# A change to a kernel

A Trainium2 kernel in raw Bass. Each change is traced through the code before it is run; then its result is given, and at the end why.

## The inputs

From the reference program:

~~~python
D_MODEL = 1024
BATCH = 1
SEQ = 256
DEPTH = 1
DEC_BATCH = 8
DEC_SEQ = 1
PAST_LEN = 2048
PAGE_SIZE = 128
HEAD_DIM = 64
N_HEADS = D_MODEL // HEAD_DIM
H_SB = N_HEADS // 2
H_DIL = N_HEADS - H_SB
D_SB = H_SB * HEAD_DIM
D_DIL = H_DIL * HEAD_DIM
ROT_DIM = HEAD_DIM // 4
ROPE_THETA = 500000.0
DILATED_PATTERNS = ((128, 1), (512, 4), (2048, 16))
WIN_MAX = max(w for w, _ in DILATED_PATTERNS)
Q_BLOCK = 128
SB_BIAS_INIT = -6.0
PEER_HEADS = 8
PEER_N_KEYS = 128
PEER_N_EXPERTS = PEER_N_KEYS * PEER_N_KEYS
PEER_D_KEY = 256
PEER_TOPK = 16
TOK_BLOCK = 128
NORM_EPS = 1e-6
kernel_name = "hymba_stickbreak_dilated_peer_step"
_drawn_inputs = setup_inputs
def setup_inputs(seed: int = 0) -> dict:
    key = jax.random.key(seed)
    ks = jax.random.split(key, 24)
    n_pages = PAST_LEN // PAGE_SIZE
    n_used = DEC_BATCH * n_pages
    n_phys = n_used + max(1, n_used // 4)
    buf = min(WIN_MAX, PAST_LEN)
    d_in = 3 * D_SB + 3 * D_DIL
    def nrm(k, shape, scale=1.0):
        return scale * jax.random.normal(k, shape, jnp.float32)
    page_table = jax.random.permutation(ks[0], n_phys)[:n_used].reshape(DEC_BATCH, n_pages).astype(jnp.int32)
    return {
        "x_prompt": nrm(ks[1], (BATCH, SEQ, D_MODEL)),
        "x_sample": nrm(ks[2], (DEC_BATCH, DEC_SEQ, D_MODEL)),
        "cache_sb_k": nrm(ks[3], (DEPTH, n_phys, PAGE_SIZE, H_SB, HEAD_DIM)),
        "cache_sb_v": nrm(ks[4], (DEPTH, n_phys, PAGE_SIZE, H_SB, HEAD_DIM)),
        "cache_dil_k": nrm(ks[5], (DEPTH, DEC_BATCH, buf, H_DIL, HEAD_DIM)),
        "cache_dil_v": nrm(ks[6], (DEPTH, DEC_BATCH, buf, H_DIL, HEAD_DIM)),
        "page_table": page_table,
        "c_prompt": nrm(ks[7], (BATCH, D_MODEL)),
        "c_sample": nrm(ks[8], (DEC_BATCH, D_MODEL)),
        "w_ada": nrm(ks[9], (DEPTH, D_MODEL, 6 * D_MODEL), 0.5 * D_MODEL ** -0.5),
        "b_ada": nrm(ks[10], (DEPTH, 6 * D_MODEL), 0.02),
        "norm_mix": 1.0 + nrm(ks[11], (DEPTH, D_MODEL), 0.02),
        "w_in": nrm(ks[12], (DEPTH, D_MODEL, d_in), D_MODEL ** -0.5),
        "sb_bias": SB_BIAS_INIT + nrm(ks[22], (DEPTH, H_SB), 0.1),
        "norm_out_sb": 1.0 + nrm(ks[13], (DEPTH, D_SB), 0.02),
        "norm_out_dil": 1.0 + nrm(ks[14], (DEPTH, D_DIL), 0.02),
        "w_out": nrm(ks[15], (DEPTH, D_MODEL, D_MODEL), D_MODEL ** -0.5),
        "norm_ffn": 1.0 + nrm(ks[16], (DEPTH, D_MODEL), 0.02),
        "w_peer_q": nrm(ks[17], (DEPTH, D_MODEL, PEER_HEADS * PEER_D_KEY), D_MODEL ** -0.5),
        "peer_sub_keys": nrm(ks[18], (DEPTH, PEER_HEADS, 2, PEER_N_KEYS, PEER_D_KEY // 2), (PEER_D_KEY // 2) ** -0.5),
        "peer_u": nrm(ks[19], (DEPTH, PEER_N_EXPERTS, D_MODEL), D_MODEL ** -0.5),
        "peer_v": nrm(ks[20], (DEPTH, PEER_N_EXPERTS, D_MODEL), PEER_HEADS ** -0.5),
        "norm_final": 1.0 + nrm(ks[21], (D_MODEL,), 0.02),
    }
def setup_inputs(seed=0):
    import zlib
    import numpy as np
    out = dict(_drawn_inputs(seed))
    spreads = {}
    factors = {'norm_mix': 2.949,
     'norm_out_sb': 8.0,
     'norm_out_dil': 8.0,
     'norm_ffn': 7.263,
     'norm_final': 2.753}
    for name, (base, spread) in spreads.items():
        noise = np.random.default_rng([zlib.crc32(name.encode()), seed]).standard_normal(out[name].shape)
        drawn = base * np.exp(spread * noise) if base else spread * noise
        out[name] = __import__('jax').numpy.asarray(drawn.astype(out[name].dtype))
    for name, factor in factors.items():
        out[name] = (out[name] * factor).astype(out[name].dtype)
    return out
~~~

## The kernel

This version passes the check below. Parts that the changes do not touch are left out, as marked.

~~~python
from contextlib import ExitStack
import numpy as np
import concourse.bass as bass
from concourse import mybir
F32 = mybir.dt.float32
I32 = mybir.dt.int32
U32 = mybir.dt.uint32
ALU = mybir.AluOpType
ACT = mybir.ActivationFunctionType
AX = mybir.AxisListType.X
P = 128
D = 1024
KC = D // P
SEQ = 256
NB = 8
NTOK = SEQ + NB
HD = 64
NH = 8
DG = NH * HD
NPG = 16
# ... lines 21 to 23 left out
ADA_CH, QKV_CH, OUT_CH, PQ_CH = 6 * D // WC, 6 * DG // WC, D // WC, 2 * D // WC
QA, KA, VA, QB_, KB_, VB_ = (DG * n for n in range(6))
CHUNKS = ADA_CH + QKV_CH + OUT_CH + PQ_CH
KVP = 2
KVS = 4
CPB = NPG // KVP
TOPK = 16
NKEY = 128
NSLOT = 8
# ... lines 33 to 38 stand in the diff
SCALE = HD ** -0.5
LOWEST = -3.0e38
MASKED = -1.0e30
# ... lines 42 to 48 stand in the diff
def constants():
    c = np.zeros((P, NCONST), np.float32)
    def put(name, a):
        at, n = _CONST[name]
        c[:a.shape[0], at:at + n] = a.reshape(a.shape[0], n)
    p, f = np.arange(P)[:, None], np.arange(P)[None, :]
    put("ident", (p == f).astype(np.float32))
    put("tri", (p >= f).astype(np.float32))
    put("ones", np.ones((P, P), np.float32))
    put("later", (p < f).astype(np.float32))
    def count(d):
        d = np.asarray(d)
        return sum(((d >= 0) & (d <= w) & (d % s == 0)).astype(np.float32) for w, s in ((128, 1), (512, 4), (2048, 16)))
    cnt = np.concatenate([count(p - f), count(P + p - f), count(p - f)], 1)
    put("cnt", cnt)
    put("dbias", np.where(cnt > 0, 0.0, MASKED).astype(np.float32))
    far = np.full(P, -1)
    mid, long = far.copy(), far.copy()
    mid[:DIL_ROWS] = 512 - 4 * np.arange(DIL_ROWS)
    mid[DIL_ROWS] = 0
    long[:DIL_ROWS] = 2048 - 16 * np.arange(DIL_ROWS)
    scnt = np.tile(count(np.concatenate([P - np.arange(P), mid, long])), (NB * NH, 1))
    put("scnt", scnt)
    put("sbias", np.where(scnt > 0, 0.0, MASKED).astype(np.float32))
    inv = np.float32(500000.0) ** (-np.arange(8, dtype=np.float32) / np.float32(8))
    pos = np.concatenate([np.arange(SEQ), np.full(P, PAST)]).astype(np.float32)
    ang = (pos[:, None] * inv[None, :]).astype(np.float32)
    rope = np.concatenate([np.cos(ang), np.sin(ang)], 1).reshape(3, P, 16).transpose(1, 0, 2)
# ... lines 77 to 84 stand in the diff
    def __init__(self, sem, base=0):
        self.sem, self.base, self.n = sem, base, 0
    def inc(self, instruction):
        instruction.then_inc(self.sem, 1)
# ... lines 89 to 93 left out
def build(nc, A):
    ctx = ExitStack()
    with ctx:
        def sb(name, shape, dt=F32):
            return ctx.enter_context(nc.sbuf_tensor(name, shape, dt))
        def sem(name):
            return ctx.enter_context(nc.semaphore(name))
        const = sb("const", [P, NCONST])
        def cst(name):
            at, n = _CONST[name]
            return const[:, at:at + n]
        ident, tri, ones, later = cst("ident"), cst("tri"), cst("ones"), cst("later")
        m_rows = sb("m_rows", [9, 4, D])
        m_all = sb("m_all", [P, 4, D])
        x = sb("x", [P, 3, D])
        H = sb("H", [P, 3, D])
        HT = sb("HT", [P, KC * NTOK])
        QKV = sb("QKV", [P, 3, 6 * DG])
        R = sb("R", [P, NSLOT, 2 * D])
        Z = sb("Z", [P, 3, NPG * NB * NH])
        nffn = sb("nffn", [9, D])
        b24 = sb("b24", [ADA_CH, WC])
        zd = sb("zd", [P, 3, NB * NH])
        zrow = sb("zrow", [NB * NH, 384])
        pd = sb("pd", [P, 3, NB * NH])
        cT = sb("cT", [P, KC, 9])
        bsel = sb("bsel", [ADA_CH, 2, 9])
        sbb = sb("sbb", [P, NH])
        gcol = sb("gcol", [P, KC])
        pages = sb("pages", [1, NB * NPG], I32)
        stat = sb("stat", [P, 32])
        ast = sb("ast", [P, 2, NPG, NH])
        selst = sb("selst", [NH, 2, NB])
        msk = sb("msk", [NH, DG])
# ... lines 128 to 133 stand in the diff
        wgt = sb("wgt", [P, TOPK])
        diag = sb("diag", [P, 4, P])
        hT = HT[:, :].rearrange("p (c n) -> p c n", c=KC)
        Rf = R[:, :, :].rearrange("p s n -> p (s n)")
        W = [R[:, s, :].rearrange("p (c n) -> p c n", c=KC) for s in range(WSLOTS)]
# ... lines 139 to 141 left out
        DK = [m_flat[:, s * 3 * DG:(s + 1) * 3 * DG].rearrange("p (g n) -> p g n", g=3) for s in range(2)]
        DV = [R[:, 6 + s, 0:3 * DG].rearrange("p (g n) -> p g n", g=3) for s in range(2)]
        subk = R[:, WSLOTS, :].rearrange("p (g n) -> p g n", g=16)
        QB = Rf[:, 6 * 2048:8 * 2048].rearrange("p (b n) -> p b n", b=NB)
        z4 = Z[:, 0, :].rearrange("p (g b h) -> p g b h", g=NPG, b=NB)
        z1, zt, zl = Z[:, 0, :], Z[:, 1, :], Z[:, 2, :]
        cwork = [Z[0:9, n, :] for n in range(3)]
        Hf = H[:, :, :].rearrange("p t n -> p (t n)")
        aw = [Hf[:, n * 768:(n + 1) * 768].rearrange("p (j n) -> p j n", j=2) for n in range(3)]
        stq = Hf[:, 2304:2560].rearrange("p (t n) -> p t n", t=2)
        stk = Hf[:, 2560:2816].rearrange("p (t n) -> p t n", t=2)
        qk = HT[:, 0:512]
        pT = HT[:, 512:1280].rearrange("p (j n) -> p j n", j=2)
        Qf = QKV[:, :, :].rearrange("p t n -> p (t n)")
# ... lines 156 to 162 stand in the diff
        tsm = tw[:, 1536:2048]
        tv = [tsm[:, 0:16], tsm[:, 16:32]]
        tif = [tsm[:, 32:48], tsm[:, 48:64]]
        cv, ctop_d, ctop_e = tsm[:, 64:80], tsm[:, 80:96], tsm[:, 96:112]
        eidf, row_f, col_f, e1f, e2f = (tsm[:, 112 + 16 * n:128 + 16 * n] for n in range(5))
        tst = tsm[:, 200:204]
        tiu = [sb("tiu0", [P, TOPK], U32), sb("tiu1", [P, TOPK], U32)]
        ciu = sb("ciu", [P, TOPK], U32)
        cint = sb("cint", [P, 2, TOPK], U32)
        ps = ctx.enter_context(nc.psum_tensor("ps", [P, 8, 512], F32))
        names = """c9_in c_in x_in small_in w_used sel_ready ada_mm ada_ev bc_mm bc_ev cs_ready cT_mm cT_ev m1_ready
          h_ssq h_rt h_ready hT_mm hT_ev qkv_ev qb_mm qb_ev k_used rot_done new_out kv_out z_l z_abs z_suf
          z_s z_e zz_a dk_used qd_mm qd_ev dT_mm dm_ready de_ready dp_ready dU_mm pd_ev rots st_ready t_mm t_ev
# ... lines 176 to 182 stand in the diff
        k_ready = [sem(f"k_ready{n}") for n in range(KVS)]
        v_ready = [sem(f"v_ready{n}") for n in range(KVS)]
        dk_ready = [sem(f"dk_ready{n}") for n in range(2)]
        dv_ready = [sem(f"dv_ready{n}") for n in range(2)]
# ... lines 187 to 189 left out
        DILS = ((0, P, bass.ds(PAST - P, P)), (1, DIL_ROWS, bass.ds(PAST - 512, DIL_ROWS, step=4)),
                (2, DIL_ROWS, bass.ds(0, DIL_ROWS, step=16)))
# ... lines 192 to 199 left out
        def window_rows(eng, to, b, slot, src, new, ready):
            rows = src[bass.ds(b, 1), :].rearrange("a (r n) -> (a r) n", n=DG)
            for g, n, sel in DILS:
                eng.dma_start(to[slot][0:n, g, :], rows[sel, :]).then_inc(ready[slot], 16)
            eng.dma_start(to[slot][DIL_ROWS:DIL_ROWS + 1, 1, :],
                          new[bass.ds(b, 1), (PAST - 1) * DG:]).then_inc(ready[slot], 16)
        @block.sync
        def _(sp):
            sp.dma_start(cwork[0], A["c9"]).then_inc(s["c9_in"], 16)
            sp.dma_start(const[:, :], A["consts"]).then_inc(s["c_in"], 16)
            sp.dma_start(cwork[2], A["norm_mix"].to_broadcast([9, D])).then_inc(s["c_in"], 16)
            sp.dma_start(b24[:, :], A["b_ada"]).then_inc(s["c_in"], 16)
            for t in range(3):
                sp.dma_start(x[0:TP[t], t, :], A["x"][t * P:t * P + TP[t], :]).then_inc(s["x_in"], 16)
            sp.dma_start(nffn[:, :], A["norm_ffn"].to_broadcast([9, D])).then_inc(s["small_in"], 16)
            sp.dma_start(sbb[:, :], A["sb_bias"].to_broadcast([P, NH])).then_inc(s["small_in"], 16)
            sp.dma_start(gcol[:, :], A["g_out"]).then_inc(s["small_in"], 16)
            sp.dma_start(pages[:, :], A["pages"]).then_inc(s["small_in"], 16)
            sp.wait_ge(s["small_in"], 64)
            def page_chunk(b, c, cache, ready, waits):
                for sm, v in waits:
                    sp.wait_ge(sm, v)
                for g in range(KVP):
                    page = sp.value_load(pages[0:1, bass.ds(b * NPG + c * KVP + g, 1)], min_val=0, max_val=cache.shape[0] - 1)
                    sp.dma_start(KV[c % KVS][:, g, :],
                                 cache[bass.ds(page, 1)].rearrange("a p n -> (a p) n")).then_inc(ready[c % KVS], 16)
# ... lines 226 to 248 left out
            for name, col in (("sb_k", KA), ("sb_v", VA), ("dil_k", KB_), ("dil_v", VB_)):
                for t in range(2):
                    sp.dma_start(A[name + "_p"][t * P:(t + 1) * P, :], QKV[:, t, col:col + DG]).then_inc(s["kv_out"], 16)
            for name, col in (("sb_k_n", KA), ("sb_v_n", VA)):
                sp.dma_start(A[name], QKV[0:NB, 2, col:col + DG]).then_inc(s["kv_out"], 16)
# ... lines 254 to 277 left out
            sp.dma_start(subk, A["subk"].rearrange("p (g n) -> p g n", g=16)).then_inc(s["subk_in"], 16)
# ... lines 279 to 281 left out
            sp.dma_start(m_all[:, SHIFT2, :], A["norm_final"].to_broadcast([P, D])).then_inc(s["fin_in"], 16)
            for n, (t, dst) in enumerate(((0, A["y_p"][0:P, :]), (1, A["y_p"][P:SEQ, :]), (2, A["y_s"]))):
                sp.wait_ge(s["y_ready"], n + 1)
                sp.dma_start(dst, H[0:TP[t], t, :]).then_inc(s["y_out"], 16)
# ... lines 286 to 288 left out
            sp.wait_ge(s["y_out"], 48)
        @block.gpsimd
        def _(pool):
            for k in range(WSLOTS):
                pool.dma_start(R[:, k, :], A["wts"][k]).then_inc(w_ready[k], 16)
# ... lines 294 to 302 left out
            for t in range(3):
# ... lines 304 to 311 left out
                for out, a, b in ((rot[0], x1, cos), (rot[1], x2, sin), (rot[2], x2, cos), (rot[3], x1, sin)):
                    last = pool.tensor_tensor(out, a, b, ALU.mult)
# ... lines 314 to 316 left out
                pool.tensor_tensor(x2, rot[2], rot[3], ALU.add).then_inc(s["rot_done"], 1)
            pool.wait_ge(s["rot_done"], 6)
            pool.dma_start(A["dil_k_s"][:, (PAST - 1) * DG:], QKV[0:NB, 2, KB_:KB_ + DG]).then_inc(s["new_out"], 16)
            pool.dma_start(A["dil_v_s"][:, (PAST - 1) * DG:], QKV[0:NB, 2, VB_:VB_ + DG]).then_inc(s["new_out"], 16)
# ... lines 321 to 323 left out
            for b in range(2):
                window_rows(pool, DK, b, b, A["dil_k"], A["dil_k_s"], dk_ready)
            weight_rounds(9, 10)
            with pool.Fori(1, NB // 2) as i:
                for j in range(2):
                    pool.wait_ge(s["dk_used"], i * 2 + (j - 1))
                    window_rows(pool, DK, i * 2 + j, j, A["dil_k"], A["dil_k_s"], dk_ready)
            weight_rounds(10, CHUNKS // WSLOTS)
            def head_rows(i, par, first):
                pool.wait_ge(s["top_done"], i + 1)
                pool.tensor_copy(idst[:, par, :], idx[:, bass.ds(i, 1), :].rearrange("p a n -> p (a n)")
                                 ).then_inc(s["id_st"], 1)
                wait_apart(pool, s["id_st"], i + 1)
                for k in range(TOPK):
                    if first and row_slot(k) < WSLOTS:
                        pool.wait_ge(s["w_used"], CHUNKS - WSLOTS + row_slot(k) + 1)
                    elif first and row_slot(k) == WSLOTS:
                        pool.wait_ge(s["score_mm"], UNITS)
                    if not (first and k < NSLOT):
                        wait_apart(pool, s["e_used"], i * TOPK + (k - NSLOT + 1))
                    pool.indirect_dma_start(
                        out=R[:, row_slot(k), :], out_offset=None, in_=A["uv"],
                        in_offset=bass.IndirectOffsetOnAxis(ap=idst[:, par, k:k + 1], axis=0),
                    ).then_inc(e_ready[k % NSLOT], 16)
            head_rows(0, 0, True)
            head_rows(1, 1, False)
# ... lines 350 to 363 stand in the diff
            def w_round(r, k):
                pe.wait_ge(w_ready[k], r * 16 + 16)
            pe.wait_ge(s["c_in"], 48)
            pe.wait_ge(s["cs_ready"], 1)
# ... lines 368 to 379 left out
            def spread_rows(order, n, banks, mm, ev):
                for m, slot in enumerate(q for q in order for _ in range(2)):
                    if m >= len(banks):
                        pe.wait_ge(ev, n + m - len(banks) + 1)
                    pe.matmul(ps[:, banks[m % len(banks)], :], ident[0:9, 8:9].to_broadcast([9, P]),
                              m_rows[:, slot, (m % 2) * 512:(m % 2 + 1) * 512], start=True, stop=True).then_inc(mm, 1)
            def turn_tile(n0, t, banks, ready, mm):
                pe.wait_ge(ready, n0 + t + 1)
                if t < 2:
                    for half, bank in enumerate(banks):
                        for c in range(4):
                            last = pe.transpose(ps[:, bank, c * P:(c + 1) * P],
                                                H[:, t, (4 * half + c) * P:(4 * half + c + 1) * P], ident)
                        last.then_inc(mm, 1)
                else:
                    for c in range(KC):
                        last = pe.transpose(ps[:, banks[0], c * NB:(c + 1) * NB], H[0:NB, t, c * P:(c + 1) * P],
# ... lines 397 to 599 left out
            def query_group(r, k, j, first):
# ... lines 601 to 605 left out
                for c in range(KC):
                    last = pe.matmul(ps[:, j, 0:NTOK], W[k][:, c, j * P:(j + 1) * P], hT[:, c, :],
                                     start=(c == 0), stop=(c == KC - 1))
                last.then_inc(s["w_used"] if j else s["pq_mm"], 1)
            def score_group(r, k, j, first):
# ... lines 611 to 614 left out
                for t in range(2):
                    last = pe.matmul(ps[:, 2 + j, t * P:(t + 1) * P], eq[:, j, t * P:(t + 1) * P],
                                     subk[:, bass.ds(m, 1), :].rearrange("p a n -> p (a n)"), start=True, stop=True)
# ... lines 618 to 624 left out
            pq_round(0, True)
            with pe.Fori(1, 2) as r:
                pq_round(r, False)
            pe.wait_ge(s["pq_ev"], 16)
# ... lines 629 to 639 stand in the diff
                for q in range(2):
                    pe.matmul(ps[:, banks + q, :], zeroP, H[:, t, q * 512:(q + 1) * 512], start=True, stop=False,
                              skip_group_check=True)
                with pe.Fori(0, NH) as h:
                    for k in range(TOPK):
                        pe.wait_ge(s["diag_done"], h * TOPK + (t * 128 + k + 1))
                        for q in range(2):
                            last = pe.matmul(ps[:, banks + q, :], diag[:, k % 4, :],
                                             R[:, row_slot(k), D + q * 512:D + (q + 1) * 512],
                                             start=False, stop=False, skip_group_check=True)
                        last.then_inc(s["e_used"], 1)
            zeroP = tw[:, 2048:2048 + P]
            pe.wait_ge(s["z_v"], 1)
            experts(0, 4)
# ... lines 654 to 665 stand in the diff
            act.wait_ge(s["c9_in"], 16)
            act.activation(cwork[1], cwork[0], ACT.Exp, scale=-1.0).then_inc(s["act"], 1)
            act.wait_ge(s["cT_mm"], 1)
            act.activation(cT[:, :, :], ps[:, 7, 0:72].rearrange("p (c n) -> p c n", c=KC), ACT.Copy
                           ).then_inc(s["cT_ev"], 1)
            def stage_sel(a, k):
                act.activation(bsel[:, k % 2, :], ident[0:ADA_CH, bass.ds(a, 1)].to_broadcast([ADA_CH, 9]), ACT.Copy
                               ).then_inc(s["sel_ready"], 1)
            def ada_ev(r, sel, k, slot, bank):
                a = (r + sel) * WSLOTS + k
                act.wait_ge(s["ada_mm"], a + 1)
                act.activation(m_rows[:, bass.ds(slot, 1), k * WC:(k + 1) * WC].rearrange("p a n -> p (a n)"),
                               ps[0:9, bank + k % 2, 0:WC], ACT.Copy).then_inc(s["ada_ev"], 1)
# ... lines 679 to 686 left out
            def spread_ev(order, n, banks, mm, ev):
                for m, slot in enumerate(q for q in order for _ in range(2)):
                    act.wait_ge(mm, n + m + 1)
                    act.activation(m_all[:, slot, (m % 2) * 512:(m % 2 + 1) * 512], ps[:, banks[m % len(banks)], :],
                                   ACT.Copy).then_inc(ev, 1)
            spread_ev((SHIFT1, SCALE1), 0, (4, 5, 6, 7), s["bc_mm"], s["bc_ev"])
            def turn_ev(n0, mm, ev):
                for n in range(5):
                    act.wait_ge(mm, n0 + n + 1)
                    if n < 4:
                        t, half = divmod(n, 2)
                        act.activation(hT[:, 4 * half:4 * half + 4, t * P:(t + 1) * P],
                                       ps[:, n, :].rearrange("p (c n) -> p c n", c=4), ACT.Copy).then_inc(ev, 1)
                    else:
                        act.activation(hT[:, :, SEQ:NTOK], ps[:, 4, 0:64].rearrange("p (c n) -> p c n", c=KC), ACT.Copy
# ... lines 702 to 712 left out
            def queries_ev(mm, ev):
                for b in range(NB):
                    act.wait_ge(mm, b + 1)
                    act.activation(QB[:, b, :], ps[:, 4 + b % 4, :], ACT.Copy).then_inc(ev, 1)
# ... lines 717 to 720 left out
            def stage_pair(g, colq, colk):
                act.activation(stq, QKV[:, 0:2, bass.ds(colq + g * P, P)], ACT.Copy)
                act.activation(stk, QKV[:, 0:2, bass.ds(colk + g * P, P)], ACT.Copy).then_inc(s["st_ready"], 1)
            def turned_pair(i):
                act.wait_ge(s["t_mm"], i + 1)
                act.activation(qk, ps[:, 0, :], ACT.Copy).then_inc(s["t_ev"], 1)
# ... lines 727 to 750 left out
            def stage_b(i, j, first, src, ready, used):
# ... lines 752 to 754 left out
                act.activation(selst[:, j, :], cst("unit8")[0:NH, bass.ds(i * NB, NB)], ACT.Copy).then_inc(ready, 1)
# ... lines 756 to 763 left out
            def dilated_turned(g):
                act.wait_ge(s["d_tr"], g + 1)
                act.activation(pT, ps[:, 1:3, 0:384], ACT.Copy).then_inc(s["d_pT"], 1)
# ... lines 767 to 794 left out
            act.activation(zrow[:, :], zrow[:, :], ACT.Exp, bias=stat[0:64, 9:10], scale=SCALE).then_inc(s["de_ready"], 1)
            stage_b(NB - 1, 1, False, zsrc, s["ast_ready"], s["oA_mm"])
            act.wait_ge(s["dU_mm"], 1)
            act.activation(pd[:, :, :], ps[:, 2, 0:192].rearrange("p (g n) -> p g n", g=3), ACT.Copy).then_inc(s["pd_ev"], 1)
            act.wait_ge(s["ff_ready"], 1)
            act.activation(stat[:, 4:8], stat[:, 10:14], ACT.Sqrt).then_inc(s["f_rt"], 1)
# ... lines 801 to 808 left out
            act.wait_ge(s["ff_ready"], 2)
            act.activation(stat[0:NB, 8:10], stat[0:NB, 14:16], ACT.Sqrt).then_inc(s["f_rt"], 1)
            spread_ev((SHIFT2, SCALE2, GATE2), 2, (4, 5, 6, 7), s["bc2_mm"], s["bc2_ev"])
# ... lines 812 to 814 left out
            def pq_ev(r, k, first):
                for j in range(2):
                    m = r * 8 + (2 * k + j)
                    if j == 0:
                        act.wait_ge(s["pq_mm"], r * 4 + (k + 1))
                    else:
# ... lines 821 to 828 stand in the diff
                    h = r * 4 + k
                    act.wait_ge(s["score_mm"], m + 1)
                    act.activation(S[:, bass.ds(h, 2, step=NH), j, :],
                                   ps[:, 2 + j, 0:256].rearrange("p (t n) -> p t n", t=2), ACT.Copy
# ... lines 833 to 839 left out
                if k == 2:
                    top_exp(0)
            for k in range(WSLOTS):
                pq_ev(1, k, False)
# ... lines 844 to 860 stand in the diff
                    for q in range(2):
                        last = act.activation(wgt[:, k + q:k + q + 1], gel[:, k + q:k + q + 1], ACT.Copy,
                                              scale=gst[:, k + q:k + q + 1])
                    last.then_inc(s["w_done"], 1)
                    act.wait_ge(s["w_done"], i * (TOPK // 2) + (k // 2 + 1))
# ... lines 866 to 877 stand in the diff
                    if top is not None and k == 13:
                        top_exp(top)
            def final_root(t):
                act.wait_ge(s["ff_ready"], t + 3)
                act.activation(stat[0:TP[t], 17:18], stat[0:TP[t], 16:17], ACT.Sqrt).then_inc(s["f_rt"], 1)
# ... lines 883 to 889 left out
            head_weights(2 * NH, decode=True)
# ... lines 891 to 893 left out
        def _(dve):
            ch = Count(s["dve"])
            def step(ins):
                ch.inc(ins)
                ch.wait(dve)
            dve.wait_ge(s["act"], 1)
            dve.wait_ge(s["c9_in"], 16)
            step(dve.tensor_scalar(cwork[1], cwork[1], 1.0, None, ALU.add))
            step(dve.reciprocal(cwork[1], cwork[1]))
            dve.tensor_tensor(cwork[0], cwork[0], cwork[1], ALU.mult).then_inc(s["cs_ready"], 1)
            def sums(n):
                for t in range(3):
                    last = dve.tensor_tensor_reduce(H[0:TP[t], t, :], x[0:TP[t], t, :], x[0:TP[t], t, :], 1.0, 0.0,
                                                    ALU.mult, ALU.add, stat[0:TP[t], t:t + 1])
                step(last)
                dve.tensor_scalar(stat[:, 0:3], stat[:, 0:3], 1.0 / D, EPS, ALU.mult, ALU.add).then_inc(s["h_ssq"], 1)
                dve.wait_ge(s["h_rt"], n)
                step(dve.reciprocal(stat[:, 0:3], stat[:, 4:7]))
            def modulate(scale, shift):
                for t in range(3):
# ... lines 914 to 916 left out
                    dve.tensor_tensor(H[0:n, t, :], H[0:n, t, :], b, ALU.add).then_inc(s["h_ready"], 1)
# ... lines 918 to 928 left out
            def page_scores(b, chunks):
                kc = Count(s["kst"], b * CPB + chunks[0])
                for c in chunks:
# ... lines 932 to 936 left out
                    dve.tensor_reduce(z4[:, c * KVP:(c + 1) * KVP, bass.ds(b, 1), :].rearrange("p g a h -> p g (a h)"),
                                      kv.rearrange("p g (h d) -> p g h d", h=NH), AX, ALU.add).then_inc(s["k_used"], 1)
# ... lines 939 to 944 left out
            with dve.Fori(0, NH // 2) as g:
                dve.wait_ge(s["sc_mm"], g + 1)
                for j in range(2):
                    dve.tensor_scalar(aw[0][:, j, :], ps[:, 1 + j, 0:384], SCALE, sbb[:, bass.ds(g * 2 + j, 1)],
                                      ALU.mult, ALU.add).then_inc(s["s_l"], 1)
# ... lines 950 to 955 left out
                dve.tensor_tensor(both(aw[1]), both(aw[1]), lat, ALU.mult).then_inc(s["s_L"], 1)
# ... lines 957 to 963 left out
                dve.tensor_tensor(both(aw[2]), both(aw[2]), lat, ALU.mult).then_inc(s["s_am"], 1)
# ... lines 965 to 968 left out
            def dilated_max(g):
# ... lines 970 to 980 left out
                dve.tensor_scalar(stat[:, 20:24], stat[:, 24:28], -SCALE, None, ALU.mult).then_inc(s["d_zm"], 1)
# ... lines 982 to 999 left out
            def window_scores(g, j):
# ... lines 1001 to 1005 left out
                dve.tensor_reduce(zd[:, :, bass.ds(g * (2 * NH) + j * NH, NH)],
                                  kv.rearrange("p g (h d) -> p g h d", h=NH), AX, ALU.add).then_inc(s["dk_used"], 1)
            dve.wait_ge(s["k_used"], NB * CPB)
            zv = z1.rearrange("p (n h) -> p n h", h=NH)
            dve.scalar_tensor_tensor(zv, zv, SCALE, sbb[:, :].rearrange("p (a h) -> p a h", a=1).to_broadcast([P, P, NH]),
                                     ALU.mult, ALU.add).then_inc(s["z_l"], 1)
# ... lines 1012 to 1016 left out
            for g in range(NPG - 2, -1, -1):
                nxt = slice((g + 1) * 64, (g + 2) * 64)
                ins = dve.tensor_tensor(zt[:, g * 64:(g + 1) * 64], zl[:, nxt], zt[:, nxt], ALU.add)
# ... lines 1020 to 1030 left out
            def block_rows(i, j, first, mm, per, ready, used):
# ... lines 1032 to 1034 left out
                dve.tensor_tensor(msk[:, :], ps[0:NH, 6 + j, :], cst("hmask")[0:NH, :], ALU.mult).then_inc(ready, 1)
# ... lines 1036 to 1052 left out
            step(dve.tensor_tensor(zrow[:, :], ps[0:64, 1, 0:384], cst("sbias")[0:64, :], ALU.add))
            step(dve.tensor_reduce(stat[0:64, 8:9], zrow[:, :], AX, ALU.max))
            dve.tensor_scalar(stat[0:64, 9:10], stat[0:64, 8:9], -SCALE, None, ALU.mult).then_inc(s["dm_ready"], 1)
            dve.wait_ge(s["de_ready"], 1)
            step(dve.tensor_tensor_reduce(zrow[:, :], zrow[:, :], cst("scnt")[0:64, :], 1.0, 0.0, ALU.mult, ALU.add,
                                          stat[0:64, 8:9]))
            step(dve.reciprocal(stat[0:64, 8:9], stat[0:64, 8:9]))
            dve.tensor_scalar(zrow[:, :], zrow[:, :], stat[0:64, 8:9], None, ALU.mult).then_inc(s["dp_ready"], 1)
# ... lines 1061 to 1078 left out
            dve.tensor_scalar(stat[:, 10:14], stat[:, 10:14], 1.0 / DG, EPS, ALU.mult, ALU.add).then_inc(s["ff_ready"], 1)
            page_rows(NB - 1, 1)
            dve.wait_ge(s["f_rt"], 1)
            step(dve.reciprocal(stat[:, 10:14], stat[:, 4:8]))
# ... lines 1083 to 1085 left out
            dve.tensor_copy(QKV[0:NB, 2, QA:QA + DG], ps[0:NB, 3, :])
# ... lines 1087 to 1092 left out
            def merge_ev(n):
                dve.wait_ge(s["mg_mm"], n + 1)
                if n < 4:
                    t, half = divmod(n, 2)
                    dve.tensor_tensor(hT[:, 4 * half:4 * half + 4, t * P:(t + 1) * P],
                                      ps[:, (0, 5, 1, 2)[n], :].rearrange("p (c n) -> p c n", c=4),
                                      gcol[:, 4 * half:4 * half + 4].rearrange("p (c a) -> p c a", a=1).to_broadcast([P, 4, P]),
                                      ALU.mult).then_inc(s["mg_ev"], 1)
                else:
                    dve.tensor_tensor(hT[:, :, SEQ:NTOK], ps[:, 6, 0:64].rearrange("p (c n) -> p c n", c=KC),
                                      gcol[:, :].rearrange("p (c a) -> p c a", a=1).to_broadcast([P, KC, NB]),
                                      ALU.mult).then_inc(s["mg_ev"], 1)
# ... lines 1105 to 1107 left out
            step(dve.tensor_copy(QKV[0:NB, 2, QB_:QB_ + DG], ps[0:NB, 4, :]))
            step(group_sums(2))
            dve.tensor_scalar(stat[0:NB, 14:16], stat[0:NB, 14:16], 1.0 / DG, EPS, ALU.mult, ALU.add).then_inc(s["ff_ready"], 1)
            dve.wait_ge(s["f_rt"], 2)
            step(dve.reciprocal(stat[0:NB, 14:16], stat[0:NB, 8:10]))
            group_scale(2)
            merge_ev(4)
# ... lines 1115 to 1121 stand in the diff
                c = slice(k * WC, (k + 1) * WC)
                dve.wait_ge(s["w_used"], ADA_CH + QKV_CH + k + 1)
                if k:
                    dve.wait_ge(s["out_ev"], k)
                g1 = m_all[:, GATE1:GATE1 + 1, c].to_broadcast([P, 2, WC])
                tmp = tw[:, 0:512].rearrange("p (t n) -> p t n", t=2)
                dve.tensor_tensor(tmp, ps[:, 2 * (k % 2), :].rearrange("p (t n) -> p t n", t=2), g1, ALU.mult)
                step(dve.tensor_tensor(tw[0:NB, 512:768], ps[0:NB, 2 * (k % 2) + 1, 0:WC], m_rows[0:NB, GATE1, c], ALU.mult))
                dve.tensor_tensor(x[:, 0:2, c], x[:, 0:2, c], tmp, ALU.add)
                dve.tensor_tensor(x[0:NB, 2, c], x[0:NB, 2, c], tw[0:NB, 512:768], ALU.add).then_inc(s["out_ev"], 1)
# ... lines 1132 to 1145 left out
            def grid(a):
                return a.rearrange("p (k j) -> p k j", k=TOPK)
            def along(a, dim):
                if dim == 1:
                    return a.rearrange("p (k j) -> p k j", j=1).to_broadcast([P, TOPK, TOPK])
                return a.rearrange("p (k j) -> p k j", k=1).to_broadcast([P, TOPK, TOPK])
            TOPSTEPS = 22
            def choose(i, scores=UNITS):
                dve.wait_ge(s["score_ev"], scores)
                tk = Count(s["tks"], i * TOPSTEPS)
                tk.inc(dve.tensor_copy(sc, S[:, bass.ds(i, 1), :, :].rearrange("p a c n -> p (a c n)")))
# ... lines 1157 to 1163 left out
                tk.inc(dve.tensor_tensor(grid(cand), along(tv[0], 1), along(tv[1], 2), ALU.add))
# ... lines 1165 to 1175 left out
                for want, o in ((row_f, oh), (col_f, oh2)):
                    last = dve.tensor_tensor(grid(o), along(want, 1), along(cst("iota"), 2), ALU.is_equal)
                tk.inc(last)
                tk.wait(dve)
                for c, o in ((0, oh), (1, oh2)):
                    last = dve.tensor_tensor(grid(o), grid(o), along(tif[c], 2), ALU.mult)
                tk.inc(last)
                tk.wait(dve)
                dve.tensor_reduce(e1f, grid(oh), AX, ALU.add)
                tk.inc(dve.tensor_reduce(e2f, grid(oh2), AX, ALU.add))
                tk.wait(dve)
                tk.inc(dve.scalar_tensor_tensor(eidf, e1f, float(NKEY), e2f, ALU.mult, ALU.add))
                tk.wait(dve)
                dve.tensor_copy(idx[:, bass.ds(i, 1), :].rearrange("p a n -> p (a n)"), eidf)
                dve.wait_ge(s["tope"], i + 1)
                tk.inc(dve.tensor_reduce(tst[:, 0:1], ctop_e, AX, ALU.add))
                tk.wait(dve)
                tk.inc(dve.reciprocal(tst[:, 1:2], tst[:, 0:1]))
                tk.wait(dve)
# ... lines 1195 to 1206 stand in the diff
            def finish(t, bank, acc, value, gate):
                n = TP[t]
                dve.wait_ge(acc, value)
                dve.wait_ge(s["fin_in"], 16)
                a = ps[0:n, bank:bank + 2, :]
                Ht = H[0:n, t, :].rearrange("p (a n) -> p a n", a=2)
                step(dve.tensor_tensor(Ht, a, gate.rearrange("p (a n) -> p a n", a=2), ALU.mult))
                step(dve.tensor_tensor(x[0:n, t, :], x[0:n, t, :], H[0:n, t, :], ALU.add))
                step(dve.tensor_tensor_reduce(H[0:n, t, :], x[0:n, t, :], x[0:n, t, :], 1.0, 0.0, ALU.mult, ALU.add,
                                              stat[0:n, 18:19]))
                dve.tensor_scalar(stat[0:n, 16:17], stat[0:n, 18:19], 1.0 / D, EPS, ALU.mult, ALU.add
                                  ).then_inc(s["ff_ready"], 1)
                dve.wait_ge(s["f_rt"], t + 3)
                step(dve.reciprocal(stat[0:n, 19:20], stat[0:n, 17:18]))
                dve.scalar_tensor_tensor(H[0:n, t, :], x[0:n, t, :], stat[0:n, 19:20], m_all[0:n, SHIFT2, :], ALU.mult, ALU.mult
                                         ).then_inc(s["y_ready"], 1)
            for i in range(2):
                for _ in choose(i, scores=2 * i + 2):
                    pass
            with dve.Fori(0, NH) as h:
                dot_rows(h, 0, beside=choose(h + 2))
# ... lines 1228 to 1238 stand in the diff
         ("sb_k_n", (NB, DG), (1, NB, 1, NH, HD)), ("sb_v_n", (NB, DG), (1, NB, 1, NH, HD)),
         ("dil_k_s", (NB, PAST * DG), (1, NB, PAST, NH, HD)), ("dil_v_s", (NB, PAST * DG), (1, NB, PAST, NH, HD))]
def kernel(**inputs):
    import concourse.bacc as _bacc
    from concourse.bass_utils import run_bass_kernel_spmd as _run
    a = {k: np.asarray(v) for k, v in inputs.items()}
    def chunks(w):
        return w.reshape(KC, P, -1, WC).transpose(2, 1, 0, 3).reshape(-1, P, KC * WC)
    arrays = {
        "consts": constants(),
        "c9": np.concatenate([a["c_sample"], a["c_prompt"]], 0),
        "x": np.concatenate([a["x_prompt"].reshape(SEQ, D), a["x_sample"].reshape(NB, D)], 0),
        "b_ada": a["b_ada"].reshape(ADA_CH, WC),
        "norm_mix": a["norm_mix"].reshape(1, D),
        "norm_ffn": a["norm_ffn"].reshape(1, D),
        "norm_final": a["norm_final"].reshape(1, D),
        "sb_bias": a["sb_bias"].reshape(1, NH),
        "g_out": np.concatenate([a["norm_out_sb"], a["norm_out_dil"]], -1).reshape(KC, P).T,
        "pages": a["page_table"].reshape(1, NB * NPG),
        "wts": np.concatenate([chunks(w) for w in (a["w_ada"][0][:, :2 * D], a["w_in"][0], a["w_ada"][0][:, 2 * D:],
                                                   a["w_out"][0], a["w_peer_q"][0])], 0),
        "subk": a["peer_sub_keys"].reshape(16, NKEY, P).transpose(2, 0, 1).reshape(P, 16 * NKEY),
        "sb_k": a["cache_sb_k"].reshape(-1, P, DG),
        "sb_v": a["cache_sb_v"].reshape(-1, P, DG),
        "dil_k": a["cache_dil_k"].reshape(NB, PAST * DG),
        "dil_v": a["cache_dil_v"].reshape(NB, PAST * DG),
        "uv": np.concatenate([a["peer_u"][0], a["peer_v"][0]], -1),
    }
    arrays = {k: np.ascontiguousarray(v) for k, v in arrays.items()}
    nc = _bacc.Bacc("TRN2", target_bir_lowering=False, num_devices=1)
    A = {k: nc.dram_tensor("in_" + k, v.shape, mybir.dt.from_np(v.dtype), kind="ExternalInput").ap()
         for k, v in arrays.items()}
    for name, shape, _ in _OUTS:
        A[name] = nc.dram_tensor("out_" + name, shape, F32, kind="ExternalOutput").ap()
    build(nc, A)
    r = _run(nc, [{"in_" + k: v for k, v in arrays.items()}], core_ids=[0])
    return tuple(r.results[0]["out_" + name].reshape(final) for name, _, final in _OUTS)
~~~

## The check

Each version is built for the chip and then run in the instruction-level simulator with its race detector on. The run must end, and the outputs must be finite and agree with the reference within bounds. A version can fail by a data race, a semaphore race, a deadlock, NaN or inf, wrong values, a read of memory that it has not written, or a refusal by the build. The simulator fills memory that was never written with NaN and refuses most reads of bytes that still belong to an earlier tile.

## Change 1, to the kernel above

~~~diff
--- before.py
+++ after.py
@@ -33,6 +33,7 @@
 DIL_ROWS = 96
 UNITS = 2 * NH + 1
 PAIRS = NB * NH
+HALF = 8
 SHIFT1, SCALE1 = 2, 3
 GATE1, SHIFT2, SCALE2, GATE2 = range(4)
 EPS = 1e-6
@@ -42,7 +43,7 @@
 _CONST = {}
 _at = 0
 for _name, _n in (("ident", P), ("tri", P), ("ones", P), ("later", P), ("cnt", 384), ("dbias", 384),
-                  ("scnt", 384), ("sbias", 384), ("rope", 48), ("hmask", DG), ("unit8", 64), ("rep8", 64), ("fold8", NB), ("iota", TOPK)):
+                  ("scnt", 384), ("sbias", 384), ("rope", 48), ("hmask", DG), ("unit8", 64), ("rep8", P), ("fold8", NB), ("iota", TOPK)):
     _CONST[_name] = (_at, _n)
     _at += _n
 NCONST = _at
@@ -77,8 +78,8 @@
     put("rope", np.ascontiguousarray(rope).astype(np.float32))
     put("hmask", (np.arange(NH)[:, None] == (np.arange(DG) // HD)[None, :]).astype(np.float32))
     put("unit8", np.tile(np.eye(8, dtype=np.float32).reshape(1, 64), (P, 1)))
-    put("rep8", np.tile(np.eye(NB, dtype=np.float32), (1, NH)))
-    put("fold8", np.tile(np.eye(NB, dtype=np.float32), (NH, 1)))
+    put("rep8", np.tile(np.eye(NB, dtype=np.float32), (1, 2 * NH)))
+    put("fold8", np.tile(np.eye(NB, dtype=np.float32), (2 * NH, 1)))
     put("iota", np.tile(np.arange(TOPK, dtype=np.float32), (P, 1)))
     return c
 class Count:
@@ -128,6 +129,7 @@
         gall = sb("gall", [P, UNITS, TOPK])
         idx = sb("idx", [P, UNITS, TOPK], I32)
         idst = sb("idst", [P, 2, TOPK], I32)
+        idec = sb("idec", [P, HALF], I32)
         gst = sb("gst", [P, TOPK])
         dots = sb("dots", [P, TOPK])
         gel = sb("gel", [P, TOPK])
@@ -156,7 +158,8 @@
         S = Qf[:, 0:UNITS * 2 * NKEY].rearrange("p (i c n) -> p i c n", i=UNITS, c=2)
         tw = Qf[:, 6144:9216]
         eq = Z[:, 0, 0:2 * 512].rearrange("p (j n) -> p j n", j=2)
-        eqz = Z[:, 1, :]
+        eqz = Z[:, 1:3, :].rearrange("p a n -> p (a n)")
+        eqz4 = eqz.rearrange("p (m g n) -> p g m n", g=2, n=PAIRS)
         def row_slot(k):
             return (5, 6, 7, 0, 1, 2, 3, 4)[k % NSLOT]
         sc, rep, cand, crep, oh, oh2 = (tw[:, n * 256:(n + 1) * 256] for n in range(6))
@@ -176,7 +179,7 @@
           sc_mm s_l s_t s_L s_mm s_a s_e s_am o_mm o_ev d_zm d_e d_p d_tr d_pT d_o d_oe ast_ready v_used
           msk_ready oA_mm vd_used pdst_ready mskd_ready oB_mm mg_ready mg_mm mg_ev out_ev m2_ready bc2_mm
           bc2_ev pq_mm pq_ev score_mm score_ev top_done id_st g_st dot_done gel_done w_done diag_done
-          e_used ff_ready f_rt y_ready y_out hr_mm hr_ev dve act
+          e_used ff_ready f_rt y_ready y_out hr_mm hr_ev idec_ready dve act
           kst dst sbs dis tks subk_in z_v topsm tope fin_in""".split()
         s = {n: sem(n) for n in names}
         w_ready = [sem(f"w_ready{n}") for n in range(WSLOTS)]
@@ -350,14 +353,12 @@
             with pool.Fori(1, NH) as i:
                 head_rows(i * 2, 0, False)
                 head_rows(i * 2 + 1, 1, False)
-            pool.wait_ge(s["top_done"], UNITS)
-            pool.tensor_copy(idst[:, 0, :], idx[:, UNITS - 1, :]).then_inc(s["id_st"], 1)
-            pool.wait_ge(s["id_st"], UNITS)
-            for k in range(TOPK):
+            pool.wait_ge(s["idec_ready"], 1)
+            for k in range(HALF):
                 pool.wait_ge(s["e_used"], (UNITS - 1) * TOPK + (k - NSLOT + 1))
                 pool.indirect_dma_start(
-                    out=R[0:PAIRS, row_slot(k), :], out_offset=None, in_=A["uv"],
-                    in_offset=bass.IndirectOffsetOnAxis(ap=idst[0:PAIRS, 0, k:k + 1], axis=0),
+                    out=R[:, row_slot(k), :], out_offset=None, in_=A["uv"],
+                    in_offset=bass.IndirectOffsetOnAxis(ap=idec[:, k:k + 1], axis=0),
                 ).then_inc(e_ready[k % NSLOT], 16)
         @block.tensor
         def _(pe):
@@ -629,11 +630,11 @@
             for j in range(2):
                 for h in range(NH):
                     m = 2 * h + j
-                    last = pe.matmul(ps[0:PAIRS, 0, j * NKEY:(j + 1) * NKEY], eqz[:, m * PAIRS:(m + 1) * PAIRS],
+                    last = pe.matmul(ps[:, 0, j * NKEY:(j + 1) * NKEY], eqz[:, m * P:(m + 1) * P],
                                      subk[:, m, :], start=(h == 0), stop=(h == NH - 1))
             last.then_inc(s["score_mm"], 1)
             for q in range(2):
-                last = pe.matmul(ps[0:PAIRS, 6 + q, :], cst("rep8")[0:NB, :], H[0:NB, 2, q * 512:(q + 1) * 512],
+                last = pe.matmul(ps[:, 6 + q, :], cst("rep8")[0:NB, :], H[0:NB, 2, q * 512:(q + 1) * 512],
                                  start=True, stop=True)
             last.then_inc(s["hr_mm"], 1)
             def experts(t, banks):
@@ -654,12 +655,12 @@
             pe.wait_ge(s["hr_ev"], 1)
             experts(1, 6)
             pe.wait_ge(s["score_ev"], UNITS)
-            for k in range(TOPK):
+            for k in range(HALF):
                 pe.wait_ge(s["diag_done"], (UNITS - 1) * TOPK + k + 1)
                 for q in range(2):
-                    last = pe.matmul(ps[0:NB, q, :], diag[0:PAIRS, k % 4, 0:NB],
-                                     R[0:PAIRS, row_slot(k), D + q * 512:D + (q + 1) * 512],
-                                     start=(k == 0), stop=(k == TOPK - 1))
+                    last = pe.matmul(ps[0:NB, q, :], diag[:, k % 4, 0:NB],
+                                     R[:, row_slot(k), D + q * 512:D + (q + 1) * 512],
+                                     start=(k == 0), stop=(k == HALF - 1))
                 last.then_inc(s["e_used"], 1)
         @block.scalar
         def _(act):
@@ -821,8 +822,9 @@
                         act.wait_ge(s["w_used"], r * 4 + (ADA_CH + QKV_CH + OUT_CH + k + 1))
                     if not (first and k == 0):
                         act.wait_ge(s["score_mm"], m - 1)
-                    act.activation(eqz[:, bass.ds(r * (4 * (2 * PAIRS + NB)) + (k * (2 * PAIRS + NB) + j * PAIRS), NB)],
-                                   ps[:, j, SEQ:NTOK], ACT.Copy)
+                    h = r * 4 + k
+                    act.activation(eqz4[:, :, m, h * NB:(h + 1) * NB],
+                                   ps[:, j, SEQ:NTOK].rearrange("p (a n) -> p a n", a=1).to_broadcast([P, 2, NB]), ACT.Copy)
                     act.activation(eq[:, j, 0:SEQ], ps[:, j, 0:SEQ], ACT.Copy).then_inc(s["pq_ev"], 1)
                 for j in range(2):
                     m = r * 8 + (2 * k + j)
@@ -844,17 +846,21 @@
                 if k == 1:
                     top_exp(1)
             act.wait_ge(s["score_mm"], 17)
-            act.activation(S[0:PAIRS, UNITS - 1, :, :], ps[0:PAIRS, 0, 0:2 * NKEY].rearrange("p (c n) -> p c n", c=2),
+            act.activation(S[:, UNITS - 1, :, :], ps[:, 0, 0:2 * NKEY].rearrange("p (c n) -> p c n", c=2),
                            ACT.Copy).then_inc(s["score_ev"], 1)
             act.wait_ge(s["hr_mm"], 1)
-            act.activation(H[0:PAIRS, 2, :].rearrange("p (a n) -> p a n", a=2), ps[0:PAIRS, 6:8, :], ACT.Copy
+            act.activation(H[:, 2, :].rearrange("p (a n) -> p a n", a=2), ps[:, 6:8, :], ACT.Copy
                            ).then_inc(s["hr_ev"], 1)
-            def weights(i):
+            def weights(i, decode):
                 act.wait_ge(s["top_done"], i + 1)
-                act.activation(gst[:, :], gall[:, bass.ds(i, 1), :].rearrange("p a n -> p (a n)"), ACT.Copy
-                               ).then_inc(s["g_st"], 1)
+                if decode:
+                    act.activation(gst[0:PAIRS, 0:HALF], gall[0:PAIRS, i, 0:HALF], ACT.Copy)
+                    act.activation(gst[PAIRS:P, 0:HALF], gall[PAIRS:P, i, HALF:TOPK], ACT.Copy).then_inc(s["g_st"], 1)
+                else:
+                    act.activation(gst[:, :], gall[:, bass.ds(i, 1), :].rearrange("p a n -> p (a n)"), ACT.Copy
+                                   ).then_inc(s["g_st"], 1)
                 act.wait_ge(s["g_st"], i + 1)
-                for k in range(0, TOPK, 2):
+                for k in range(0, HALF if decode else TOPK, 2):
                     act.wait_ge(s["dot_done"], i * TOPK + (k + 2))
                     act.activation(gel[:, k:k + 2], dots[:, k:k + 2], ACT.Gelu_apprx_tanh).then_inc(s["gel_done"], 1)
                     act.wait_ge(s["gel_done"], i * (TOPK // 2) + (k // 2 + 1))
@@ -866,12 +872,11 @@
                     for q in range(2):
                         yield k + q
             def head_weights(i, first=False, top=None, decode=False):
-                for k in weights(i):
+                for k in weights(i, decode):
                     if not (first and k < 4):
                         act.wait_ge(s["e_used"], i * TOPK + (k - 3))
                     if decode:
-                        act.activation(diag[0:PAIRS, k % 4, 0:NB], cst("fold8")[0:PAIRS, :], ACT.Copy,
-                                       scale=wgt[0:PAIRS, k:k + 1]).then_inc(s["diag_done"], 1)
+                        act.activation(diag[:, k % 4, 0:NB], cst("fold8"), ACT.Copy, scale=wgt[:, k:k + 1]).then_inc(s["diag_done"], 1)
                     else:
                         act.activation(diag[:, k % 4, :], ident, ACT.Copy, scale=wgt[:, k:k + 1]
                                        ).then_inc(s["diag_done"], 1)
@@ -1115,7 +1120,6 @@
             dve.wait_ge(s["kv_out"], 160)
             dve.wait_ge(s["new_out"], 32)
             dve.memset(eqz, 0.0)
-            step(dve.memset(S[:, UNITS - 1, :, :].rearrange("p b n -> p (b n)"), 0.0))
             dve.memset(tw[:, 2048:2048 + P], 0.0).then_inc(s["z_v"], 1)
             dve.wait_ge(s["bc2_ev"], 2)
             for k in range(OUT_CH):
@@ -1195,12 +1199,12 @@
                 dve.tensor_scalar(gall[:, bass.ds(i, 1), :].rearrange("p a n -> p (a n)"), ctop_e, tst[:, 1:2], None,
                                   ALU.mult).then_inc(s["top_done"], 1)
                 assert tk.n == TOPSTEPS, tk.n
-            def dot_rows(i, t, n=P, beside=()):
+            def dot_rows(i, t, rows=TOPK, beside=()):
                 parts = iter(beside)
-                for k in range(TOPK):
+                for k in range(rows):
                     dve.wait_ge(e_ready[k % NSLOT], i * 32 + 16 * (k // NSLOT + 1))
-                    u = R[0:n, row_slot(k), 0:D]
-                    dve.tensor_tensor_reduce(u, u, H[0:n, t, :], 1.0, 0.0, ALU.mult, ALU.add, dots[0:n, k:k + 1]
+                    u = R[:, row_slot(k), 0:D]
+                    dve.tensor_tensor_reduce(u, u, H[:, t, :], 1.0, 0.0, ALU.mult, ALU.add, dots[:, k:k + 1]
                                              ).then_inc(s["dot_done"], 1)
                     if k % 4 == 3:
                         next(parts, None)
@@ -1228,11 +1232,16 @@
             finish(0, 4, s["e_used"], NH * TOPK, m_all[:, GATE2, :])
             with dve.Fori(0, NH - 1) as h:
                 dot_rows(h + 8, 1, beside=choose(h + 10))
+            dve.wait_ge(s["top_done"], UNITS)
+            for half in range(2):
+                p = slice(half * PAIRS, (half + 1) * PAIRS)
+                last = dve.tensor_copy(idec[p, :], idx[p, UNITS - 1, half * HALF:(half + 1) * HALF])
+            last.then_inc(s["idec_ready"], 1)
             dot_rows(2 * NH - 1, 1)
             dve.wait_ge(s["hr_ev"], 1)
-            dot_rows(2 * NH, 2, n=PAIRS)
+            dot_rows(2 * NH, 2, rows=HALF)
             finish(1, 6, s["e_used"], 2 * NH * TOPK, m_all[:, GATE2, :])
-            finish(2, 0, s["e_used"], UNITS * TOPK, m_rows[0:NB, GATE2, :])
+            finish(2, 0, s["e_used"], 2 * NH * TOPK + HALF, m_rows[0:NB, GATE2, :])
 _OUTS = [("y_p", (SEQ, D), (1, SEQ, D)), ("y_s", (NB, D), (NB, 1, D)),
          ("sb_k_p", (SEQ, DG), (1, 1, SEQ, NH, HD)), ("sb_v_p", (SEQ, DG), (1, 1, SEQ, NH, HD)),
          ("dil_k_p", (SEQ, DG), (1, 1, SEQ, NH, HD)), ("dil_v_p", (SEQ, DG), (1, 1, SEQ, NH, HD)),
~~~

### Trace

1. Hunks in order.
 - HALF=8.
 - `rep8` grows from 64 to P columns; `fold8` is filled on 128 rows.
 - New `idec` [P,8] I32.
 - `eqz` becomes Z rows 1 and 2 (2048 columns), with view `eqz4` [P,2,16,64].
 - New semaphore `idec_ready`.
 - Pool's decode gather: 8 rows on 128 partitions, offsets from `idec`.
 - PE: decode scores and `rep8` matmuls write 128 partitions (banks 0, 6, 7); the expert loop runs 8 trips.
 - ACT: `eqz4` write; S and H evacuations on 128 partitions; `weights(i, decode)`; full `diag`.
 - DVE: the S memset and its step are gone; `dot_rows(rows=)`; two copies into `idec`; `finish(2)` waits for 2*NH*TOPK+HALF.

2. Constants. `rep8` is eye(8) tiled (1,16), so (8,128), and `put` reshapes to (8,128) with n=128. `fold8` is tiled (16,1), so (128,8) with n=8. Row p of `fold8` has its one at p%8, and column p of `rep8` has its one at p%8. Both give batch b for p = g*64+h*8+b.

3. Space, in bytes per partition. R 65536, QKV 36864, x and H 24576, m_rows and m_all 32768, HT 8448, Z 12288, nffn 4096: 184576. b24 (WC=256) 1024, zrow 1536, zd and pd 1536, cT and bsel 360: 189032. const is 2824 columns, 11296: 200328. msk 2048, gall and idx 2176, idst 128, idec 32, ast 1024, selst 64, stat 128, diag 2048, pages 512: 208488. gst, dots, gel, wgt 256; tiu and ciu 192; cint 128; sbb and gcol 64: 209128. The usable SBUF is about 208 KiB. Growth is 256+32 bytes and it fits. About 136 semaphores are named; the core has 256, of which some are reserved.

4. Does the `eqz4` write land where the matmul reads? For r=0,k=0,j=0: m=0,h=0, columns 0..7 and 64..71. For r=0,k=3,j=1: m=7,h=3, columns 7*128+24.. and 7*128+88... For r=1,k=3,j=1: m=15,h=7, last column 15*128+64+63=2047, inside 2048. ACT's r is a Python integer (`pq_ev(1, k, False)`), so plain slices work. The PE reads `eqz[:, m * P:(m + 1) * P]` with m=2h+j: output partition g*64+h*8+b receives only head h. Both halves get the same scores. The operand is a [P,1,8] PSUM view broadcast to [P,2,8], legal for ScalarE reading PSUM, and the destination is fp32 SBUF.

5. Is Z row 2 free when DVE clears it? It aliases `zl` and `cwork[2]`. DVE's suffix loop reads `zl` earlier in its own queue. ACT's last staging from `zsrc`, `stage_b(NB - 1, 1, ...)`, precedes the matmul counted by `oA_mm`, and `page_rows(NB - 1, 1)` on DVE comes before the memset. If `zsrc` is row 2, that chain covers it. The lines defining `zsrc`, and those at 139-141, are left out; no printed later reader of row 2 exists. ACT's writes to `eqz4` follow `pq_mm`, whose inputs depend on DVE's later x updates and modulate. DVE is a strict FIFO, and the following `step` calls in the OUT loop wait on increments after the memset.

6. Does removing the S memset leave anything unwritten? `choose(16)` copies S[:,16] on all P. ACT now writes `S[:, UNITS - 1, :, :]` from `ps[:, 0, 0:256]` on 128 partitions, and the PE wrote 128 partitions there (j=0 and j=1 each 128 columns). The rows are covered. The removed step fenced the memset; its neighbours, the `eqz` memset and the `tw` memset at 2048, are disjoint, and the loop writes `tw` 0:512 and 512:768. ACT's overwrite of QKV row 1 columns 1024..1279 comes after DVE's `kv_out` 160 wait through the same chain as rows 0..63.

7. Banks. In bank 0, the j=1 start clears bits after j=0 has stopped, so no open partial sum is lost. Bank 0's ACT readers are done by `pq_ev` 16. Banks 6 and 7 were last evacuated on ACT by the GATE2 spread, ahead of `pq_ev` in its queue. `experts(1, 6)` waits `hr_ev`, after ACT's 128-partition read. The decode group on banks 0 and 1 waits `score_ev` 17.

8. H[:,2,:] rows 64..127: ACT writes all before `hr_ev`. DVE waits `hr_ev` before `dot_rows(2 * NH, 2, rows=HALF)`. The old `aw`, `stq` and `stk` aliases belong to the attention phase, long finished for every row. No NaN enters.

9. `idec`. `choose(16)` runs beside unit 14 (h=6), so `top_done` reaches 17 before DVE waits for it; there is no self-block. Copies: partitions 0..63 take idx columns 0..7, partitions 64..127 take 8..15. Values below 16384 survive fp32 conversion. The first copy has no increment; the second follows it in the strict FIFO queue and carries `idec_ready`. Does Pool's wait close a cycle? DVE reaches the copy before `dot_rows(15)`, needing only units up to 14, which Pool has issued. No cycle.

10. Slot reuse in the gather. k=0 waits `e_used` 249, the release of unit 15's row 8 (15*16+9); k=7 waits 256. `row_slot` matches. `e_ready[k]` holds 512 after 16 units; the gather makes 528, and DVE waits 16*32+16=528. The DMA shape R[:, slot, :] with [128,1] offsets is that of `head_rows`.

11. Counts for decode. ACT waits `dot_done` 258, 260, 262, 264; DVE makes 256+8. `gel_done` and `w_done` waits are 129..132. `g_st` 17 comes from the second gate copy, whose predecessor is earlier in the same FIFO. diag reuse: k=0 waits 253 (unit 15's k=12, slot 0), k=4 waits 257, k=7 waits 260. PE waits `diag_done` 257..264 and raises `e_used` to 264. `finish(2)` waits 256+8=264; `finish(1)` 256. DVE overwriting `dots[:,k]` follows the gather, hence unit 15's row k+8, hence ACT's read of row k.

12. `id_st` stops at 16. Its printed waits are i+1 for i up to 15. Is anything starved? None printed asks for 17.

13. Values. Both halves run the same selection on the same scores, so ranks agree; the gate sum is over all 16 before the split. Half 0 takes gates 0..7 with idx 0..7, half 1 gates 8..15 with idx 8..15. The contraction over 128 partitions through `fold8` adds both halves for each b. start is k=0, stop k=7. The result equals the old 16-row sum up to rounding.

14. Weighing. Operands are legal, counts close, no cycle and no unwritten row was found. The riskiest new access is the clearing of Z row 2, covered by `page_rows(NB - 1, 1)`; next is Pool's read of `idec`, closed by `pool.wait_ge(s["idec_ready"], 1)`. Left-out aliases are the residual risk. The forecast is a pass.

Verdict before the run: it passes the check (chance of passing: 90 in 100).

### Result

The version passed the check.

## Why change 1 passed

A near version failed with a data race:

~~~text
RaceCondition: Serialization hazard (Pool instruction with Q7 core 4 reading SBUF partitions 64-79 then Pool instruction with Q7 core 0 reading SBUF partitions 64-79): the earlier instruction completes at semaphore $227 >= 512 and engine Pool has only waited for $227 >= 496 when the current instruction issues; two Q7 cores both reading, or both writing, the same 16 SBUF partitions at the same time can corrupt data and hang the Pool engine (seen on trn2 hardware). Make the Pool engine wait for the earlier instruction's completion before it issues the current one.
Earlier instruction:
[cut]
~~~

From that version to this one:

~~~diff
--- before.py
+++ after.py
@@ -130,4 +130,5 @@
         idx = sb("idx", [P, UNITS, TOPK], I32)
         idst = sb("idst", [P, 2, TOPK], I32)
+        idec = sb("idec", [P, HALF], I32)
         gst = sb("gst", [P, TOPK])
         dots = sb("dots", [P, TOPK])
@@ -179,5 +180,5 @@
           msk_ready oA_mm vd_used pdst_ready mskd_ready oB_mm mg_ready mg_mm mg_ev out_ev m2_ready bc2_mm
           bc2_ev pq_mm pq_ev score_mm score_ev top_done id_st g_st dot_done gel_done w_done diag_done
-          e_used ff_ready f_rt y_ready y_out hr_mm hr_ev dve act
+          e_used ff_ready f_rt y_ready y_out hr_mm hr_ev idec_ready dve act
           kst dst sbs dis tks subk_in z_v topsm tope fin_in""".split()
         s = {n: sem(n) for n in names}
@@ -353,13 +354,10 @@
                 head_rows(i * 2, 0, False)
                 head_rows(i * 2 + 1, 1, False)
-            pool.wait_ge(s["top_done"], UNITS)
-            pool.tensor_copy(idst[0:PAIRS, 0, 0:HALF], idx[0:PAIRS, UNITS - 1, 0:HALF])
-            pool.tensor_copy(idst[PAIRS:P, 0, 0:HALF], idx[PAIRS:P, UNITS - 1, HALF:TOPK]).then_inc(s["id_st"], 1)
-            pool.wait_ge(s["id_st"], UNITS)
+            pool.wait_ge(s["idec_ready"], 1)
             for k in range(HALF):
                 pool.wait_ge(s["e_used"], (UNITS - 1) * TOPK + (k - NSLOT + 1))
                 pool.indirect_dma_start(
                     out=R[:, row_slot(k), :], out_offset=None, in_=A["uv"],
-                    in_offset=bass.IndirectOffsetOnAxis(ap=idst[:, 0, k:k + 1], axis=0),
+                    in_offset=bass.IndirectOffsetOnAxis(ap=idec[:, k:k + 1], axis=0),
                 ).then_inc(e_ready[k % NSLOT], 16)
         @block.tensor
@@ -1235,4 +1233,9 @@
             with dve.Fori(0, NH - 1) as h:
                 dot_rows(h + 8, 1, beside=choose(h + 10))
+            dve.wait_ge(s["top_done"], UNITS)
+            for half in range(2):
+                p = slice(half * PAIRS, (half + 1) * PAIRS)
+                last = dve.tensor_copy(idec[p, :], idx[p, UNITS - 1, half * HALF:(half + 1) * HALF])
+            last.then_inc(s["idec_ready"], 1)
             dot_rows(2 * NH - 1, 1)
             dve.wait_ge(s["hr_ev"], 1)
~~~

The easiest break is the regrouping of the decode indices: partitions 64 to 127 need columns 8 to 15, so one copy starts at partition 64. The near version did it on Pool, with `pool.tensor_copy(idst[PAIRS:P, 0, 0:HALF], idx[PAIRS:P, UNITS - 1, HALF:TOPK])`. Cores count from the operand's start, so core 0 reads partitions 64-79 there, while a whole-height Pool instruction serves them with core 4.

The message's 512 fits the last completion of an `e_ready` semaphore in unit 15 (15*32+32), and 496 the one before. The earlier instruction is therefore likely a second-half gather of unit 15, reading `idst[:, par, k:k + 1]`. The waits on `e_used` up to 248 imply only 496, and waits on `top_done` and `id_st` add nothing about that gather. The rule comes from the message.

This version makes the copy with `dve.tensor_copy(idec[p, :], ...)`. Pool then only does `pool.wait_ge(s["idec_ready"], 1)` and gathers through `idec[:, k:k + 1]` from partition 0, so core and partitions stay matched. `idec` is separate from `idst`, so gathers still in flight are not overwritten. The DVE wait on `top_done` at UNITS precedes the copies, and the increment sits on the second one. The simulator pass settles nothing about the chip.

The trace in hindsight. Step 9 with step 10 decided it: DVE writes `idec`, `idec_ready` orders Pool's read, and the gather keeps the shape of `head_rows`. Neither says that a Pool operand starting at partition 64 changes the core map, which is the risk the near run exposes.

Step 7 is false in "last evacuated on ACT by the GATE2 spread". With six pieces over banks (4, 5, 6, 7), GATE2 takes 4 and 5; banks 6 and 7 last held SCALE2. Its conclusion holds, since the same ACT call drains them earlier.

Step 5 (`zsrc`), step 7 (earlier users of bank 0) and step 8 (end of the attention phase) rested partly on left-out lines. The pass settles these doubts for the simulator only.

To carry over. When a Pool compute instruction is given an operand that starts above partition 0, check which core reads each group of 16 partitions and whether Pool has waited for earlier Pool instructions, gathers included, that read those partitions with another core.
